# A change to a kernel

A Trainium2 kernel in raw Bass. Each change is traced through the code before it is run; then its result is given, and at the end why.

## The inputs

From the reference program:

~~~python
D_MODEL = 1024
BATCH = 1
SEQ = 256
DEPTH = 2
HEAD_DIM = 64
N_HEADS = D_MODEL // HEAD_DIM
N_HEADS_A = N_HEADS // 2
N_KV_A = N_HEADS_A // 4
N_HEADS_B = N_HEADS - N_HEADS_A
D_FF = 4 * D_MODEL
GRID_W = 64
AXIAL_THETA = 10000.0
ROPE_THETA = 500000.0
ROPE_DIM = HEAD_DIM // 4
BLOCK_Q = 128
DILATED_PATTERNS = ((128, 1), (512, 4), (2048, 16))
NORM_EPS = 1e-6
NEG_INF = -1e30
QA_W = N_HEADS_A * HEAD_DIM
KVA_W = N_KV_A * HEAD_DIM
QB_W = N_HEADS_B * HEAD_DIM
IN_W = QA_W + 2 * KVA_W + 3 * QB_W
MIX_W = QA_W + QB_W
D_MIX = D_MODEL
A_HEADS = (3 * D_MIX) // (8 * HEAD_DIM)
A_WIDTH = A_HEADS * HEAD_DIM
IDX_HEADS = 4
IDX_DIM = HEAD_DIM
DSA_TOPK_MAX = 256
B_HEADS = D_MIX // (4 * HEAD_DIM)
B_QK_DIM = HEAD_DIM // 2
B_WIDTH = B_HEADS * HEAD_DIM
SUBLN_EPS = 1e-5
C_HEADS = A_HEADS
C_WIDTH = C_HEADS * HEAD_DIM
MOBA_BLOCK = 256
MOBA_TOPK = 3
ROPE_FRACTION = 4
MAX_POS_OFFSET = 1024
Q_BLOCK = 128
MOBA_Q_BLOCK = 32
D_FF_2 = 2816
N_EXPERTS = 8
TOP_K_EXPERTS = 2
def setup_inputs(seed=0):
    out = dict(first_inputs(seed))
    for name, value in second_inputs(seed + 1).items():
        if name != "x":
            out[name + "_2"] = value
    return out
def setup_inputs(seed=0):
    import zlib
    import numpy as np
    out = dict(_drawn_inputs(seed))
    spreads = {}
    factors = {'q_norm': 4.516,
     'k_norm': 4.526,
     'out_norm_a': 2.868,
     'out_norm_b': 3.338,
     'diff_lambda_2': 8.0,
     'diff_subln_2': 8.0,
     'b_ada_2': 2.916,
     'g_attn_2': 8.0,
     'g_ffn_2': 7.713,
     'g_final_2': 5.496}
    for name, (base, spread) in spreads.items():
        noise = np.random.default_rng([zlib.crc32(name.encode()), seed]).standard_normal(out[name].shape)
        drawn = base * np.exp(spread * noise) if base else spread * noise
        out[name] = __import__('jax').numpy.asarray(drawn.astype(out[name].dtype))
    for name, factor in factors.items():
        out[name] = (out[name] * factor).astype(out[name].dtype)
    return out
~~~

## The kernel

This version passes the check below. Parts that the changes do not touch are left out, as marked.

~~~python
from contextlib import ExitStack
import itertools
import numpy as np
import concourse.bass as bass
from concourse import mybir
F32 = mybir.dt.float32
F32R = mybir.dt.float32r
I32 = mybir.dt.int32
ALU = mybir.AluOpType
ACT = mybir.ActivationFunctionType
AX = mybir.AxisListType
P = 128
D = 1024
SEQ = 256
TT = SEQ // P
KC = D // P
DEPTH = 2
# ... lines 18 to 51 left out
COL = 512
# ... lines 53 to 69 left out
X_SP, X_PT = 4352, 6400
# ... lines 71 to 155 left out
def build(nc, A, out):
    ctx = ExitStack()
    with ctx:
# ... lines 159 to 186 left out
        att = sb("att", [P, 4, 20, TT])
# ... lines 188 to 195 left out
        ident, ones, before, iota = k_("ident"), k_("ones"), k_("before"), k_("iota")
        def scr(o, n, *shape):
            a = slab[:, S_RAW + o:S_RAW + o + n]
            if len(shape) == 2:
                a = a.rearrange("p (a b) -> p a b", a=shape[0])
            if len(shape) == 3:
                a = a.rearrange("p (a b c) -> p a b c", a=shape[0], b=shape[1])
            return a
# ... lines 204 to 206 left out
        lam = scr(X_LAM, DEPTH * 4 * 32, DEPTH, 4 * 32)
        ang = scr(X_ANG, 4 * TT * 12, 4, TT * 12)
        posf = scr(X_POS, TT)
        lgT = slab[0:NE, S_RAW + X_YE:S_RAW + X_YE + SEQ]
        lams = scr(X_LAMS, 4 * DEPTH)
        wr = scr(X_WR, KC * NE, KC, NE)
        rt = big[:, C_RT:C_RT + 14 * TT * NE].rearrange("p (i t e) -> p i t e", i=14, t=TT)
        prj = big[:, 0:TT * IN2].rearrange("p (t n) -> p t n", t=TT)
        htf = scr(X_HTF, KC * SEQ, KC, SEQ)
        qkT = scr(X_QKT, 17 * SEQ, 17, SEQ)
        bank = [ctx.enter_context(nc.psum_tensor(f"bank{i}", [P, COL], F32)) for i in range(8)]
# ... lines 218 to 237 left out
        sc_done, mx_done, ex_done, nrm_done = sem("sc_done"), sem("mx_done"), sem("ex_done"), sem("nrm_done")
        pta_t, pta_done, ptb_t, ptb_done = sem("pta_t"), sem("pta_done"), sem("ptb_t"), sem("ptb_done")
        av_done, ysq_done, yh_done, yl_done = sem("av_done"), sem("ysq_done"), sem("yh_done"), sem("yl_done")
# ... lines 241 to 289 left out
        UNITS = {l: N1 if l < DEPTH else N2 for l in LAYERS}
        UNIT0 = {l: sum(UNITS[m] for m in LAYERS if m < l) for l in LAYERS}
        ND = B2
        PAIR0 = {l: UNIT0[l] - ND * max(0, l - DEPTH) for l in LAYERS}
        SCALE, SCALE32 = HD ** -0.5, (HD // 2) ** -0.5
        def is_diff(l, u):
            return l >= DEPTH and u < ND
        def pairs_before(l, u):
            return PAIR0[l] + (u if l < DEPTH else max(0, u - ND))
        def chunks(l, u):
            if l < DEPTH:
                return ((0, 2), (1, 3), (4, 6), (5, 7))[u] if u < B1 else (8 + u - B1, 12 + (u - B1) // 2)
            if u < ND:
                return 3 + u // 2, 5 + u // 2
            if u < ND + C2 // 2:
                return 7 + 2 * (u - ND), 8 + 2 * (u - ND)
            return 13 + u - ND - C2 // 2, 16
        def bases(l, u):
            if is_diff(l, u):
                return [(HD * (u % 2) + 32 * s, 32) for s in range(2)]
            return [(HD * s, HD) for s in range(2)]
        def v_columns(l, u):
            if l < DEPTH:
                return [VB1 + HD * (2 * u + s) for s in range(2)] if u < B1 else [VA1 + HD * ((u - B1) // 2)] * 2
            if u < ND:
                return [VB2 + HD * u]
            if u < ND + C2 // 2:
                return [VC2 + HD * (2 * (u - ND) + s) for s in range(2)]
            return [VA2] * 2
        def y_chunk(l, u):
            if l < DEPTH:
                return 4 + u if u < B1 else u - B1
            return 5 + u - ND if u < ND + C2 // 2 else u - ND - C2 // 2
# ... lines 323 to 339 left out
        FA, FB, SC, OB = (4, 5), (6, 7), (0, 1, 2), 3
# ... lines 341 to 345 left out
        ATT2_BANKS, FF2_BANKS = (6, 7, 2, 3), (2, 3, 4, 5)
        GROUPS1, GROUPS2 = 5, 7
        PGE0 = {l: FREE_BANKS + TT * sum(GROUPS1 if m < DEPTH else GROUPS2 for m in LAYERS if m < l) for l in LAYERS}
        ROOTS1, ROOTS2 = 6, 2 * TT + 1
        ROOT_LAST = sum(ROOTS1 if m < DEPTH else ROOTS2 for m in LAYERS) + 2
        ROOT0 = {l: sum(ROOTS1 if m < DEPTH else ROOTS2 for m in LAYERS if m < l) + (l >= DEPTH) for l in LAYERS}
        PARTS = 2 * TT
        PART_SUM = 28
        def splits_before(m):
            return 4 * min(m, 2 * DEPTH) + KC * max(0, m - 2 * DEPTH)
        def att_slot(k):
            return k
        def mlp_slot(k):
            return (k + KC // 2) % KC
        def turned_at(k, banks):
            j = k % (KC // 2)
            return bank[(LOW_BANKS, banks)[k // (KC // 2)][j // 2]][:, (j % 2) * SEQ:(j % 2 + 1) * SEQ]
        STEPS0 = {l: sum(steps(m) for m in LAYERS if m < l) for l in LAYERS}
        def mod_row(l, v):
            return mods[l:l + 1, 2 * v:2 * v + 2, :].rearrange("a r n -> a (r n)").broadcast_to([P, D])
        def mod_columns(l, v):
            return mods[l, 2 * v:2 * v + 4, :].rearrange("r (k p) -> p (r k)", p=P)
        def w_in_of(l):
            return (A["w_in"] if l < DEPTH else A["w_in_2"])[l % DEPTH].rearrange("(k p) n -> p k n", p=P)
        def w_out_of(l):
            return (A["w_out"] if l < DEPTH else A["w_out_2"])[l % DEPTH].rearrange("(k p) n -> p k n", p=P)
        NORMED = TT * 2 * DEPTH
        g_final, y_scaled = big[:, 0:D], big[:, D:2 * D]
        squared = scr(X_HTF, TT * D, TT, D)
        def sp_set(s, u):
            return scr(X_SP + ((2 * u + s) % 4) * COL, COL, TT, SEQ)
        def pt_set(s):
            return scr(X_PT + s * COL, COL)
# ... lines 379 to 385 stand in the diff
                return prj[:, s, IN1:IN1 + SEQ]
            return big[:, C_RT + SEQ * (s - 2):C_RT + SEQ * (s - 1)]
        q_rows = h[:, :, 2 * P:2 * P + HA * HD]
        k_rows = h[:, :, 2 * P + HA * HD:2 * P + (HA + KVA) * HD]
        rope_rows = h[:, :, (A2 + B2) * HD:D]
        yd = h[:, :, A2 * HD:(A2 + B2) * HD]
        nrq = att[:, 0, 0:HA, :]
        row_of = att[:, 2, :, :].rearrange("p a t -> p (a t)")
        g_tables = rowg[:, 0:8 * HD].rearrange("p (a t d) -> p a t d", a=4, t=TT)
        def expert_ring(ring, i, p, t0, loads0, ahead=2):
            done = MT * p + ahead
            ring.t, ring.i, ring.raw, ring.split = t0 + i * (2 * MT) + done, done, MORE_RAW, 3
            ring.at = 0 if isinstance(i, int) and i == 0 and p == 0 and t0 == ring.start else -MORE_RAW
            ring.loads = [c + i * (2 * MT // MORE_RAW) + sum(k % MORE_RAW == s for k in range(done))
                          for s, c in enumerate(loads0)]
        def each_expert(eng, n0, body):
            body(0, 0, n0, True, False)
            with eng.Fori(0, NE // 2 - 1) as i:
                body(i, 1, 2 * i + (n0 + 1), False, False)
                body(i + 1, 0, 2 * i + (n0 + 2), False, False)
            body(NE // 2 - 1, 1, n0 + NE - 1, False, True)
        def expert_steps(eng, ring, step):
            with eng.Fori(0, (MJ - 3) // 2) as jj:
                ring.enter(jj, 6)
                step(2 * jj + 2)
                step(2 * jj + 3)
            ring.leave((MJ - 3) // 2)
            step(MJ - 1)
        def expert_after(t0, loads0):
            return t0 + NE * MT, [c + NE * MT // MORE_RAW for c in loads0]
        def hidden(f, spare=None):
            if spare is None:
                return hid_hi[:, f, :], hid_lo[:, f, :]
# ... lines 419 to 422 left out
        def gate_mul(dve, at, ntt, src, dst, banks):
            for t in range(ntt):
                dve.wait_ge(act_done, at + t + 1)
                dve.tensor_tensor(scr(dst + t * F_GATED, F_GATED), scr(src + t * F_GATED, F_GATED),
# ... lines 427 to 436 left out
        def _(sp):
# ... lines 438 to 471 left out
            def gated(wg, wu, c):
                for a in range(2):
                    def parts(r, a=a):
                        d = r.rearrange("p (k b n) -> p k b n", k=4, b=2)
                        for b, w in enumerate((wg, wu)):
# ... lines 477 to 485 left out
            def ada_piece(l, k, n):
                to = scr(X_ADA + n * PIECE, PIECE)
# ... lines 488 to 491 left out
                sp.dma_start(to.unsqueeze(1), src[:, bass.ds(k, 1), n * PIECE:(n + 1) * PIECE]).then_inc(ada_in[n], 16)
# ... lines 493 to 499 left out
            for l in LAYERS:
                m = l % DEPTH
                for i, (c, n, k0, nk) in enumerate(in_tiles(l)):
# ... lines 503 to 512 left out
                if l < DEPTH:
# ... lines 514 to 533 left out
                    sp.dma_start(scr(X_ADA, COL)[0:NROW, :], A["b_ada_2"][l].rearrange("(r n) -> r n", r=NROW)).then_inc(bias_in, 16)
                    if l == DEPTH - 1:
                        sp.wait_ge(rope_k_done, DEPTH)
                        row(A["final_norm"].rearrange("(a n) -> a n", a=1).broadcast_to([P, D]), nrow)
# ... lines 538 to 555 left out
                else:
                    stage(MORE_RAW)
                    def expert_loads(t0, loads0, n0):
# ... lines 559 to 561 left out
                        def body(i, p, n, first, last):
# ... lines 563 to 575 left out
                            if first and n0 == 0:
                                row(mod_row(m, 5), nrow)
                                sp.wait_ge(av_done, UNIT0[l] + UNITS[l])
                                sp.dma_start(g_final, A["g_final_2"].rearrange("(a n) -> a n", a=1).broadcast_to([P, D])
# ... lines 580 to 598 left out
        def _(pool):
            roots = [0]
            def root(o, n):
                roots[0] += 1
                pool.wait_ge(ms_done, roots[0])
                pool.tensor_tensor(stat[:, 2, o:o + n], stat[:, 1, o:o + n], half[:, 0:1].broadcast_to([P, n]), ALU.pow).then_inc(rstd_done, 1)
# ... lines 605 to 609 left out
            for l in range(DEPTH):
                pool.dma_start(qkg[:, l, 0, :], A["q_norm"][l:l + 1, :].broadcast_to([P, HD])).then_inc(v_in, 16)
                pool.dma_start(qkg[:, l, 1, :], A["k_norm"][l:l + 1, :].broadcast_to([P, HD])).then_inc(v_in, 16)
                pool.dma_start(subg[:, l, :], A["diff_subln_2"][l:l + 1, :].broadcast_to([P, HD])).then_inc(v_in, 16)
                pool.dma_start(lam[:, l, :], A["diff_lambda_2"][l:l + 1].rearrange("a b c -> a (b c)").broadcast_to([P, 4 * 32])
                             ).then_inc(v_in, 16)
            with nc.allow_non_contiguous_dma(reason="256 positions"):
                pool.dma_start(posi[:, :].unsqueeze(2), A["positions_2"].rearrange("a (t p) -> p t a", p=P)).then_inc(v_in, 16)
# ... lines 618 to 634 left out
            def gain_tables(l):
# ... lines 636 to 640 left out
                for i in range(2):
                    g = qkg[:, l, i, :]
                    pool.tensor_tensor(g_tables[:, 2 * i], cos, g.unsqueeze(1).broadcast_to([P, TT, HD]), ALU.mult)
# ... lines 644 to 651 left out
            for l in LAYERS:
# ... lines 653 to 679 left out
                if l < DEPTH:
                    ub = 2 * STEPS0[l]
                    def square(j):
                        for t in range(TT):
                            pool.wait_ge(act_done, ub + j * TT + t + 1)
                            a = scr(X_ACT + t * F_UP, F_UP)
                            pool.tensor_tensor(scr(X_ACT2 + t * F_UP, F_UP), a, a, ALU.mult).then_inc(sq_done, 1)
# ... lines 687 to 692 left out
        def _(dve):
# ... lines 694 to 699 left out
            def link(ins):
                dve.wait_ge(dve_chain, mark(ins))
# ... lines 702 to 754 left out
            def ada_rows(l):
                at = scr(X_ADA, COL)[0:NROW, :]
# ... lines 757 to 778 left out
            def add_gated(c, t):
                at, tmp = x[:, t, c * COL:(c + 1) * COL], scr(X_SP + t * COL, COL)
# ... lines 781 to 830 left out
            def tables():
# ... lines 832 to 842 left out
                p1 = 6.28125
                p2 = float(np.float32(round((2 * np.pi - p1) * 2 ** 21) / 2 ** 21))
                p3 = float(2 * np.pi - p1 - p2)
                for part in (p1, p2, p3):
# ... lines 847 to 876 left out
            def rope_of(v, heads, half_, cos, sin, a, b, signal):
                n = 2 * half_
                a = a.rearrange("p t (h n) -> p t h n", h=heads)
                b = b.rearrange("p t (h n) -> p t h n", h=heads)
                mark(dve.tensor_tensor(a, v[:, :, :, 0:n], cos.unsqueeze(2).broadcast_to([P, TT, heads, n]), ALU.mult))
                for o, i in ((0, half_), (half_, 0)):
                    s = sin[:, :, o:o + half_].unsqueeze(2).broadcast_to([P, TT, heads, half_])
                    mark(dve.tensor_tensor(b[:, :, :, o:o + half_], v[:, :, :, i:i + half_], s, ALU.mult))
# ... lines 885 to 890 left out
            def early(n):
                return [scr(X_SP + i * 2 * COL, TT * n, TT, n) for i in range(2)]
# ... lines 893 to 897 left out
            for l in LAYERS:
                m = l % DEPTH
                U0, NU, T0 = UNIT0[l], UNITS[l], TILE0[l]
# ... lines 901 to 917 left out
                    turn(gated_gain(m, 0), shift_of(m, 0), ATT2_BANKS)
                ring.mark()
                if l:
                    pool_tiles(2 if l < DEPTH else 3)
                if l < DEPTH:
                    lo(width_of(l, 2))
                lo(width_of(l, 3))
                if l == 0:
                    tables()
                def masked_max(u):
                    for s in range(2):
                        j = 2 * u + s
                        dve.wait_ge(sc_done, 2 * (U0 + u) + s + 1)
                        if s == 0 and u >= 2:
                            dve.wait_ge(pta_t, U0 + u - 1)
                        if s == 1 and pairs_before(l, u - 1) > PAIR0[l]:
                            dve.wait_ge(ptb_t, pairs_before(l, u - 1))
                        for t in range(TT):
                            to = sp_set(s, u)[:, t]
                            src = bank[SC[j % 3]][:, t * SEQ:(t + 1) * SEQ]
                            least = att[:, 1, j, t:t + 1]
                            if l < DEPTH and u >= B1:
                                a = 2 * (u - B1) + s
                                dve.tensor_scalar(to, src, nrq[:, a, t:t + 1], -TAKEN, ALU.mult, ALU.min, accum_out=least
                                                  ).then_inc(mx_done, 1)
                            else:
                                if l < DEPTH:
                                    mask = k_("dilated", TT, SEQ)
                                elif u < ND + C2 // 2:
                                    mask = k_("causal", TT, SEQ)
                                else:
                                    mask = scr(X_SELW, TT * SEQ, TT, SEQ)
                                dve.tensor_tensor_reduce(to, src, mask[:, t], -SCALE32 if is_diff(l, u) else -SCALE, -TAKEN,
# ... lines 951 to 969 stand in the diff
                    dve.wait_ge(av_done, U0 + u)
                    dve.tensor_copy(pt_set(1), bank[PT[1]][:, :]).then_inc(ptb_done, 1)
                def y_low(u):
                    k, half_ = y_chunk(l, u), bank[OB][:, (u % 2) * SEQ:(u % 2 + 1) * SEQ]
                    dve.wait_ge(yh_done, pairs_before(l, u) + 1)
                    if l < DEPTH:
                        hi_, lo_ = (hid_hi, hid_lo) if u < B1 else (hT_hi, hT_lo)
                        dve.scalar_tensor_tensor(lo_[:, k % 4, :], half_, gcol[:, G_OUT + KC * m + k:G_OUT + KC * m + k + 1],
                                                 hi_[:, k % 4, :].bitcast(F32), ALU.mult, ALU.subtract).then_inc(yl_done, 1)
                    else:
                        dve.tensor_tensor(hT_lo[:, k, :], half_, hT_hi[:, k, :].bitcast(F32), ALU.subtract).then_inc(yl_done, 1)
                if l < DEPTH:
                    lo(width_of(l, 4))
                    lo(width_of(l, 5))
                    pool_tiles(tiles_in(l) + len(OUT_TILES) - 6)
                    dve.wait_ge(pge_done, PGE0[l] + 2 * TT)
                    pr = [k_("pr_cos", TT, 16), k_("pr_sin", TT, 16)]
                    rope_of(heads_of(QB1, 2 * HB, HD), 2 * HB, 8, *pr, *early(2 * HB * 16), rope_b_done)
                    def squares_of(rows, heads, o, eps_in, scale):
                        link(dve.tensor_reduce(stat[:, 0, o:o + TT * heads].rearrange("p (t h) -> p t h", t=TT),
                                               rows.rearrange("p t (h d) -> p t h d", h=heads), AX.X, ALU.add))
                        dve.tensor_scalar(stat[:, 1, o:o + TT * heads], stat[:, 0, o:o + TT * heads], scale, eps_in,
                                          ALU.mult, ALU.add).then_inc(ms_done, 1)
                        roots[0] += 1
                    def axial_parts(src, heads, i, tmp):
                        v, w = heads_of(src, heads, HD), tmp.rearrange("p t (h d) -> p t h d", h=heads)
                        for t in range(TT):
                            v4 = v[:, t].rearrange("p h (b d) -> p h b d", b=2)
                            w4 = w[:, t].rearrange("p h (b d) -> p h b d", b=2)
                            s4 = g_tables[:, 2 * i + 1, t].rearrange("p (b d) -> p b d", b=2)
                            for o, k in ((0, 16), (16, 0)):
                                s = s4[:, :, o:o + 16].unsqueeze(1).broadcast_to([P, heads, 2, 16])
                                mark(dve.tensor_tensor(w4[:, :, :, o:o + 16], v4[:, :, :, k:k + 16], s, ALU.mult))
                        settle()
                        link(dve.tensor_tensor(v, v, g_tables[:, 2 * i].unsqueeze(2).broadcast_to([P, TT, heads, HD]), ALU.mult))
# ... lines 1005 to 1016 left out
                    def key_rows():
# ... lines 1018 to 1024 left out
                        r = stat[:, 2, 24:24 + KVA * TT].rearrange("p (t i) -> p t i", t=TT).unsqueeze(3)
                        to = h[:, :, 0:2 * P].rearrange("p t (i d n) -> p t i d n", i=KVA, d=2)
                        for d in range(2):
                            ins = dve.tensor_tensor(to[:, :, :, d, :], v, r.broadcast_to([P, TT, KVA, HD]), ALU.mult)
# ... lines 1029 to 1052 left out
                    for n in range(NU + 2):
                        if n < NU:
# ... lines 1055 to 1057 left out
                        if 0 <= n - 1 < NU and not both_by_act(l, n - 1):
                            second_out(n - 1)
                        if n < NU:
                            normalise(n)
                        if 0 <= n - 2 < NU:
# ... lines 1063 to 1075 left out
                else:
# ... lines 1077 to 1087 left out
                    selw = scr(X_SELW, TT * SEQ, TT, SEQ)
                    dve.wait_ge(rope_b_done, l + 1)
                    for i in range(I2):
                        n = idx_done[0] = idx_done[0] + 1
                        r = scr(X_SP, TT * SEQ, TT, SEQ)
# ... lines 1093 to 1096 left out
                        for t in range(TT):
                            w = prj[:, t, WI2 + i:WI2 + i + 1]
                            if i == 0:
                                mark(dve.tensor_tensor(selw[:, t], r[:, t], w.broadcast_to([P, SEQ]), ALU.mult))
# ... lines 1101 to 1113 left out
                            picked[t] = mark(dve.match_replace(selw[:, t], m8, selw[:, t], TAKEN))
                    def finish_picks():
                        settle()
                        link(dve.tensor_scalar(selw, selw, TAKEN / 2, MASKED, ALU.is_gt, ALU.mult))
                        link(dve.tensor_tensor(selw, selw, k_("causal", TT, SEQ), ALU.add))
                    yh4 = yd.rearrange("p t (h d) -> p t h d", h=B2)
                    squared = scr(0, TT * B2 * HD)
                    def diff_squares():
                        dve.wait_ge(av_done, U0 + ND)
                        first = att[:, 3, 0:2 * ND, :].rearrange("p (u s) t -> p s t u", s=2)[:, 0].unsqueeze(3).broadcast_to([P, TT, B2, HD])
                        dve.tensor_tensor(yh4, bank[OB][:, :].rearrange("p (t u n) -> p t u n", t=TT, u=B2), first, ALU.mult
                                          ).then_inc(yd_copied, 1)
                        dve.wait_ge(yd_copied, m + 1)
                        link(dve.tensor_tensor(squared.rearrange("p (t n) -> p t n", t=TT), yd, yd, ALU.mult))
                        o = slice(8, 8 + TT * B2)
                        link(dve.tensor_reduce(stat[:, 0, o], squared.rearrange("p (a n) -> p a n", n=HD), AX.X, ALU.add))
                        dve.tensor_scalar(stat[:, 1, o], stat[:, 0, o], 1.0 / HD, SUB_EPS, ALU.mult, ALU.add).then_inc(ms_done, 1)
                        roots[0] += 1
                    def diff_scale():
                        dve.wait_ge(rstd_done, roots[0])
                        r = stat[:, 2, 8:8 + TT * B2].rearrange("p (t h) -> p t h", t=TT).unsqueeze(3).broadcast_to([P, TT, B2, HD])
                        link(dve.tensor_tensor(yh4, yh4, r, ALU.mult))
                        for t in range(TT):
                            g = subg[:, m, :].unsqueeze(1).broadcast_to([P, B2, HD])
                            dve.tensor_tensor(yh4[:, t], yh4[:, t], g, ALU.mult).then_inc(yd_normed, 1)
                    def diff_low():
                        dve.wait_ge(ydh_done, m + 1)
                        src = bank[4][:, :].rearrange("p (k n) -> p k n", k=2)
                        dve.tensor_tensor(hT_lo[:, 3:5, :], src, hT_hi[:, 3:5, :].bitcast(F32), ALU.subtract).then_inc(ydl_done, 1)
                    def late(heads):
                        a = rope_rows
                        return [a[:, :, i * 192:i * 192 + heads * 16] for i in range(2)]
                    picks = iter(range(4 * (TOPK // 8)))
# ... lines 1147 to 1153 stand in the diff
                            dve.wait_ge(rope_c_done, m + 1)
                            rope_of(heads_of(QA2, A2 + 1, HD), A2 + 1, 8, *r64, *late(A2 + 1), None)
                            doubled(KA2, 0, rope_a_done)
                        if n < NU:
                            normalise(n)
                        if ND <= n - 2 < NU:
                            y_low(n - 2)
                        if n == 2:
                            dve.wait_ge(pge_done, PGE0[l] + 5 * TT)
                            rope_of(heads_of(QC2, 2 * C2, HD), 2 * C2, 8, *r64, *late(2 * C2), rope_c_done)
                        if n == 5:
                            diff_squares()
                        if n < 5:
                            for k in itertools.islice(picks, (10, 10, 4, 4, 4)[n]):
                                pick(k)
                        if n == 4:
                            finish_picks()
                        if n == 6:
                            diff_scale()
                        if n == 7:
                            diff_low()
                    rows_used[0] += 1
                    dve.wait_ge(row_in, 16 * rows_used[0])
                    def add_last(c, t):
                        if c and not t:
                            dve.wait_ge(part_done, PARTS * l + 1)
                        else:
                            dve.wait_ge(w_used, FREE_SPLIT + T0 + tiles_in(l) + 3 + c)
                        add_gated(c, t)
                    cross_gated(add_last, False)
                if l >= DEPTH:
                    ring.stage(3 if l < MOE else MORE_RAW, 3, 1)
                ring.mark()
# ... lines 1187 to 1199 left out
                if l < DEPTH:
                    link(dve.memset(row_of, 0.0))
                    link(dve.memset(row_of[:, NROW - 1:NROW], 1.0))
                    def ada(k, n):
                        acc = big[:, n * PIECE:(n + 1) * PIECE]
                        w = scr(X_ADA + n * PIECE, PIECE)
# ... lines 1206 to 1306 left out
                above, equal = [scr(X_MACT + a * TT * NE * NE, TT * NE * NE, TT, NE, NE) for a in range(2)]
                mine = lg.unsqueeze(3).broadcast_to([P, TT, NE, NE])
                other = lg.unsqueeze(2).broadcast_to([P, TT, NE, NE])
                mark(dve.tensor_tensor(above, other, mine, ALU.is_gt))
                link(dve.tensor_tensor(equal, other, mine, ALU.is_equal))
                link(dve.tensor_tensor(equal, equal, k_("earlier", NE, NE).unsqueeze(1).broadcast_to([P, TT, NE, NE]), ALU.mult))
# ... lines 1313 to 1319 left out
                link(dve.reciprocal(den[:, :, 0:1], den[:, :, 0:1]))
# ... lines 1321 to 1328 left out
                def lists(e, n):
# ... lines 1330 to 1333 left out
                    for t in range(TT):
                        dve.tensor_scalar(scr(X_G + t * P, P), iota, pe_[:, t], None, ALU.is_equal).then_inc(g_done, 1)
# ... lines 1336 to 1455 left out
        def _(act):
# ... lines 1457 to 1471 left out
            for l in range(DEPTH):
                for i, src in enumerate((A["out_norm_a"], A["out_norm_b"])):
# ... lines 1474 to 1477 left out
            def squares():
                for t in range(TT):
                    act.wait_ge(xu_done, updates[0] + t + 1)
                    act.activation(h[:, t, :], x[:, t, :], ACT.Square, accum_out=stat[:, 0, t:t + 1]).then_inc(ss_done, 1)
                updates[0] += TT
            def square_half(c, loaded=False):
                at = PART_SUM + TT * c
                for t in range(TT):
# ... lines 1486 to 1488 left out
                    act.activation(h[:, t, o], x[:, t, o], ACT.Square, accum_out=stat[:, 0, at + t:at + t + 1]).then_inc(ss_done, 1)
# ... lines 1490 to 1514 left out
            def ada_rows(l):
                act.wait_ge(ada_e, l + 1)
                act.dma_start(mods[l], scr(X_ADA, COL)[0:NROW, :]).then_inc(mods_out, 16)
            def ada_columns(l):
                act.wait_ge(mods_out, 16 * (l + 1))
                with nc.allow_non_contiguous_dma(reason="columns of the modulation"):
                    for a, v in enumerate((0, 3)):
                        to = modcol[:, l, 2 * KC * a:2 * KC * (a + 1)]
                        act.dma_start(to.unsqueeze(2), mod_columns(l, v).unsqueeze(2)).then_inc(mods_in[l], 16)
# ... lines 1524 to 1532 left out
            for l in LAYERS:
                m = l % DEPTH
                U0, NU, T0, Q0 = UNIT0[l], UNITS[l], TILE0[l], TURN0[l]
# ... lines 1536 to 1559 left out
                    tables()
                def empty(c, n, banks, used):
                    act.wait_ge(w_used, FREE_SPLIT + T0 + used)
                    if l < DEPTH and used == 2:
                        act.wait_ge(rstd_done, ROOT0[l] + 1)
                    for t in range(TT):
                        by = stat[:, 2, t:t + 1] if l < DEPTH else 1.0
                        act.activation(prj[:, t, c:c + n], bank[banks[t]][:, 0:n], ACT.Copy, scale=by).then_inc(pge_done, 1)
                def square_rows(rows, n, banks):
                    for t in range(TT):
                        act.activation(rows[:, t], bank[banks[t]][:, 0:n], ACT.Square, scale=stat[:, 2, t:t + 1]
                                       ).then_inc(ksq_done, 1)
                def turned_out(*bs):
                    for b in bs:
                        w, k = len(turn_of(l, b)), turn_chunk(l, b)
                        act.wait_ge(qt_done, Q0 + b + 1)
                        src = bank[(TURN_BANK1 if l < DEPTH else TURN_BANK2)[b]][:, 0:w * SEQ].rearrange("p (a n) -> p a n", a=w)
                        act.activation(qkT[:, k:k + w, :], src, ACT.Copy).then_inc(qte_done, 1)
                def soft_exp(u):
                    for s in range(2):
                        j = 2 * u + s
                        for t in range(TT):
                            act.wait_ge(mx_done, 4 * (U0 + u) + 2 * s + t + 1)
                            p = sp_set(s, u)[:, t]
                            act.activation(p, p, ACT.Exp, bias=att[:, 1, j, t:t + 1], scale=-1.0, accum_out=att[:, 2, j, t:t + 1]
                                           ).then_inc(ex_done, 1)
                def first_out(u):
                    act.wait_ge(pta_t, U0 + u + 1)
                    act.wait_ge(av_done, U0 + u)
                    act.activation(pt_set(0), bank[PT[0]][:, :], ACT.Copy).then_inc(pta_done, 1)
                def second_out(u):
                    act.wait_ge(ptb_t, pairs_before(l, u) + 1)
                    act.activation(pt_set(1), bank[PT[1]][:, :], ACT.Copy).then_inc(ptb_done, 1)
                def y_high(u):
# ... lines 1594 to 1603 stand in the diff
                    empty(QB1, COL, FA, 2)
                    hi_of(l, 4, 5)
                    empty(KB1, COL, FB, 4)
                    hi_of(l, 6, 7)
                    if l:
                        ada_columns(l - 1)
                    turned_out(0, 1, 2, 3)
                    empty(QA1, COL, FA, 6)
                    square_rows(q_rows, COL, FA)
# ... lines 1613 to 1623 stand in the diff
                            square_rows(k_rows, KVA * HD, FB)
                            hi_of(l, 8, 9)
                        if n == 1:
                            hi_of(l, 10)
                            empty(VB1, COL, FA, 9)
                        if n == 2:
                            turned_out(4, 5, 6)
                            hi_of(l, 11, 12)
                        if n == 8:
                            hi()
                        if n == 9:
                            hi()
                else:
                    empty(QI2, QB2 - QI2, FA, 2)
                    hi_of(l, 4, 5)
                    empty(QB2, COL, FB, 4)
                    if l == DEPTH:
                        ada_columns(l - 1)
                    turned_out(0, 1)
                    hi_of(l, 6, 7)
                    empty(VB2, B2 * HD, FA, 5)
                    turned_out(2, 3)
                    for n in range(NU + 2):
                        if n == 3:
                            turned_out(4, 5, 6)
                        if n == 4:
# ... lines 1650 to 1658 stand in the diff
                            empty(QC2, C2 * HD, FA, 7)
                            hi_of(l, 9)
                        if n == 1:
                            hi_of(l, 10)
                            empty(KC2, C2 * HD, FA, 9)
                            hi_of(l, 11)
                        if n == 2:
                            empty(QA2, COL, FA, 11)
                            hi_of(l, 12)
                        if n == 3:
                            hi_of(l, 13)
                        if n == 4:
                            hi_of(l, 14)
                        if n == 5:
                            empty(VC2, C2 * HD, FA, 13)
                            hi_of(l, 15)
                        if n == 6:
                            hi_of(l, 16)
                        if n == 7:
                            act.wait_ge(yd_t, m + 1)
                            act.activation(hT_hi[:, 3:5, :], bank[4][:, :].rearrange("p (k n) -> p k n", k=2), ACT.Copy
                                           ).then_inc(ydh_done, 1)
                    ring.stage(3 if l < MOE else MORE_RAW, 3, 1)
                    loads0 = list(ring.loads)
                    hi()
                    hi()
                J = steps(l)
                t0 = ring.start = FF0[l]
                if l < DEPTH:
                    cross(G_NORM2 + KC * m, mlp_slot, MLP_BANKS)
                    act.wait_ge(rstd_done, ROOT0[l] + ROOTS1)
                else:
                    square_halves()
# ... lines 1692 to 1701 left out
                if l < DEPTH:
                    def step(j, more):
# ... lines 1704 to 1707 left out
                        for t in range(TT):
                            act.activation(scr(X_ACT + t * F_UP, F_UP), bank[t][:, :], ACT.Relu, scale=stat[:, 2, t:t + 1]
# ... lines 1710 to 1718 left out
                    for t in range(TT):
                        act.activation(scr(X_ACT + t * F_UP, F_UP), bank[t][:, :], ACT.Relu, scale=stat[:, 2, t:t + 1]
# ... lines 1721 to 1738 left out
                elif l < MOE:
                    def step(j, more):
# ... lines 1741 to 1744 left out
                        for t in range(TT):
                            act.activation(scr(X_ACT + t * F_GATED, F_GATED), bank[t][:, 0:F_GATED], ACT.Silu).then_inc(act_done, 1)
# ... lines 1747 to 1759 left out
                else:
# ... lines 1761 to 1780 left out
                    def experts(t0, loads0, n0):
                        def body(i, p, n, first, last):
                            expert_ring(ring, i, p, t0, loads0)
                            te = t0 + i * (2 * MT) + MT * p
                            def step(j, up, more=True):
# ... lines 1786 to 1788 left out
                                act.activation(scr(X_MACT, F_GATED), bank[0][:, 0:F_GATED], ACT.Silu).then_inc(act_done, 1)
# ... lines 1790 to 1802 left out
                    def finish(turn_):
                        added = 4 * (turn_ * NE + NE - 1) + 1
                        for c in range(2):
                            o = slice(c * COL, (c + 1) * COL)
                            for t in range(TT):
                                at = PART_SUM + TT * c + t
                                act.wait_ge(ma_done, added + 2 * c + t + 1)
                                act.activation(squared[:, t, o], x[:, t, o], ACT.Square, accum_out=stat[:, 0, at:at + 1]
# ... lines 1811 to 1836 left out
        def _(pe):
# ... lines 1838 to 1931 left out
            def turn_hidden(at, ntt, n, src, width_, dst):
                for t in range(ntt):
                    pe.wait_ge(sq_done, at + t + 1)
                    for f in range(n):
                        ins = pe.transpose(dst[t][:, f * P:(f + 1) * P],
                                           scr(src + t * width_ + f * P, P), ident)
# ... lines 1938 to 1940 left out
            for l in LAYERS:
                m = l % DEPTH
                U0, NU, T0, Q0 = UNIT0[l], UNITS[l], TILE0[l], TURN0[l]
# ... lines 1944 to 1959 left out
                def turn_heads(b):
                    to = (TURN_BANK1 if l < DEPTH else TURN_BANK2)[b]
                    for i, (where, c) in enumerate(turn_of(l, b)):
# ... lines 1963 to 1969 left out
                def scores(u):
                    if u:
                        pe.wait_ge(mx_done, 4 * (U0 + u - 1) + 2)
                    q, k = chunks(l, u)
                    for t in range(TT):
                        for s, (base, dims) in enumerate(bases(l, u)):
                            r = slice(base, base + dims)
                            ins = pe.matmul(bank[SC[(2 * u + s) % 3]][:, t * SEQ:(t + 1) * SEQ], qkT[r, q, t * P:(t + 1) * P],
                                            qkT[r, k, :], start=True, stop=True)
                            if t == TT - 1:
                                ins.then_inc(sc_done, 1)
                def turn_scores(u):
                    n0 = 4 * (U0 + u)
                    for s in range(1 if is_diff(l, u) else 2):
                        if s == 0:
                            pe.wait_ge(nrm_done, n0 + (4 if is_diff(l, u) else 2))
                            pe.wait_ge(pta_done, U0 + u)
                        else:
                            pe.wait_ge(nrm_done, n0 + 4)
                            pe.wait_ge(ptb_done, pairs_before(l, u))
                        for k in range(TT):
                            for t in range(TT):
                                o = k * SEQ + t * P
                                ins = pe.transpose(bank[PT[s]][:, o:o + P], sp_set(s, u)[:, t, k * P:(k + 1) * P], ident)
                        ins.then_inc(ptb_t if s else pta_t, 1)
                def values(u):
                    pe.wait_ge(pta_done, U0 + u + 1)
                    vc = v_columns(l, u)
                    if is_diff(l, u):
                        for t in range(TT):
                            for k in range(TT):
                                ins = pe.matmul(bank[OB][:, t * SEQ + HD * u:t * SEQ + HD * (u + 1)],
                                                pt_set(0)[:, k * SEQ + t * P:k * SEQ + (t + 1) * P], prj[:, k, vc[0]:vc[0] + HD],
                                                start=k == 0, stop=k == TT - 1)
                    else:
                        n = pairs_before(l, u)
# ... lines 2006 to 2011 stand in the diff
                            for s in range(2):
                                ins = pe.matmul(bank[OB][HD * s:HD * (s + 1), (u % 2) * SEQ:(u % 2 + 1) * SEQ],
                                                prj[:, k, vc[s]:vc[s] + HD], pt_set(s)[:, k * SEQ:(k + 1) * SEQ],
                                                start=k == 0, stop=k == TT - 1)
                    ins.then_inc(av_done, 1)
                def squares_sum(u0, to):
                    pe.wait_ge(ysq_done, PAIR0[l] + u0 + 4)
                    pe.wait_ge(masks_in, 16)
                    for t in range(TT):
                        for i in range(4):
                            ins = pe.matmul(bank[to][:, t:t + 1], y_square(u0 + i)[:, t * P:(t + 1) * P], ones[:, 0:1],
                                            start=i == 0, stop=i == 3)
                    ins.then_inc(ys_done, 1)
                def out_tile(i, to, first, last):
                    a = OUT_TILES[i][1]
                    def left(k, t):
                        if l < DEPTH and a:
                            s = slice(t * P, (t + 1) * P)
                            return hid_hi[:, k - 4, s], hid_lo[:, k - 4, s]
                        return lhs(k, t)
                    rows_of(banks_of(to), left, COL, 4 * a, 4, first, last)
                def out_last(to, between, first):
                    q = next_low()
                    for t in range(TT):
                        for k in range(4):
                            s = slice(k * COL, (k + 1) * COL)
                            ins = product(bank[to[t]][:, :], *lhs(k, t), w_hi[:, q, s], w_lo[:, q, s], first and k == 0, k == 3)
                        if t:
                            ins.then_inc(w_used, 1)
                        else:
                            ins.then_inc(part_done, 1)
                            between()
                in_tile(0, FA, True)
# ... lines 2045 to 2047 left out
                if l < DEPTH:
# ... lines 2049 to 2054 left out
                    for n in range(NU + 2):
# ... lines 2056 to 2059 left out
                        if n < NU:
                            scores(n)
                        if 0 <= n - 1 < NU:
# ... lines 2063 to 2088 left out
                        if n == 8:
                            pe.wait_ge(mx_done, 4 * (U0 + NU))
                            out_tile(1, SC, True, True)
                    squares_sum(B1, SC[2])
                    pe.wait_ge(yl_done, PAIR0[l] + NU)
# ... lines 2094 to 2097 left out
                else:
# ... lines 2099 to 2115 left out
                    for n in range(NU + 2):
                        if n < 3:
                            pe.wait_ge(ixe_done, I2 * m + min(n + 2, I2))
                        if n == ND:
                            chunks_in(7)
                        if n < NU:
# ... lines 2122 to 2131 left out
                        if 0 <= n - 1 < NU:
# ... lines 2133 to 2136 left out
                        if n >= 2:
                            if n == ND + 2:
# ... lines 2139 to 2166 left out
                    pe.wait_ge(mx_done, 4 * (U0 + NU))
                    out_tile(1, PT, True, False)
                    pe.wait_ge(yl_done, PAIR0[l] + NU - ND)
# ... lines 2170 to 2247 left out
                def gather(n):
# ... lines 2249 to 2255 left out
                    for k in range(KC):
                        for t in range(TT):
                            ins = pe.matmul(bank[4 + k // 4][:, (k % 4) * P:(k % 4 + 1) * P], h[:, t, k * P:(k + 1) * P],
                                            scr(X_G + t * P, P), start=t == 0, stop=t == TT - 1)
                    ins.then_inc(ga_done, 1)
                    for t in range(TT):
                        ins = pe.transpose(bank[6][:, t * P:(t + 1) * P], scr(X_G + t * P, P), ident)
# ... lines 2263 to 2350 left out
~~~

## The check

Each version is built for the chip and then run in the instruction-level simulator with its race detector on. The run must end, and the outputs must be finite and agree with the reference within bounds. A version can fail by a data race, a semaphore race, a deadlock, NaN or inf, wrong values, a read of memory that it has not written, or a refusal by the build. The simulator fills memory that was never written with NaN and refuses most reads of bytes that still belong to an earlier tile.

## Change 1, to the kernel above

~~~diff
--- before.py
+++ after.py
@@ -379,7 +379,7 @@
         def dup(t, o):
             return h[:, t, o:o + HD]
         def both_by_act(l, u):
-            return l < DEPTH and u >= 2
+            return u >= 2 if l < DEPTH else u > ND
         def y_square(u):
             s = u % 4
             if s < 2:
@@ -951,19 +951,20 @@
                                                          ALU.add, ALU.min, least).then_inc(mx_done, 1)
                 def normalise(u):
                     r = att[:, 3, 2 * u:2 * u + 2, :]
-                    dve.wait_ge(ex_done, 4 * (U0 + u + 1))
-                    link(dve.reciprocal(r, att[:, 2, 2 * u:2 * u + 2, :]))
                     p0, p1 = sp_set(0, u), sp_set(1, u)
                     if is_diff(l, u):
+                        dve.wait_ge(ex_done, 4 * (U0 + u + 1))
+                        link(dve.reciprocal(r, att[:, 2, 2 * u:2 * u + 2, :]))
                         link(dve.scalar_tensor_tensor(r[:, 1, :], r[:, 1, :], nlam[:, m:m + 1], att[:, 2, 2 * u, :],
                                                       ALU.mult, ALU.mult))
                         for t in range(TT):
                             dve.scalar_tensor_tensor(p0[:, t], p1[:, t], r[:, 1, t:t + 1], p0[:, t], ALU.mult, ALU.add
                                                      ).then_inc(nrm_done, 2)
                     else:
-                        both = scr(X_SP + ((2 * u) % 4) * COL, 2 * COL, 2 * TT, SEQ)
-                        dve.tensor_tensor(both, both, r.rearrange("p s t -> p (s t)").unsqueeze(2).broadcast_to([P, 2 * TT, SEQ]),
-                                          ALU.mult).then_inc(nrm_done, 4)
+                        for s, p in enumerate((p0, p1)):
+                            dve.wait_ge(ex_done, 4 * (U0 + u) + 2 * s + 2)
+                            link(dve.reciprocal(r[:, s, :], att[:, 2, 2 * u + s, :]))
+                            dve.tensor_tensor(p, p, r[:, s, :].unsqueeze(2).broadcast_to([P, TT, SEQ]), ALU.mult).then_inc(nrm_done, 2)
                 def second_out(u):
                     k = pairs_before(l, u)
                     dve.wait_ge(ptb_t, k + 1)
@@ -1147,7 +1148,7 @@
                     for n in range(NU + 2):
                         if n < NU:
                             masked_max(n)
-                        if 0 <= n - 1 < NU and not is_diff(l, n - 1):
+                        if 0 <= n - 1 < NU and not is_diff(l, n - 1) and not both_by_act(l, n - 1):
                             second_out(n - 1)
                         if n == 3:
                             dve.wait_ge(pge_done, PGE0[l] + 6 * TT)
@@ -1594,10 +1595,10 @@
                     k, half_ = y_chunk(l, u), bank[OB][:, (u % 2) * SEQ:(u % 2 + 1) * SEQ]
                     act.wait_ge(av_done, U0 + u + 1)
                     if l < DEPTH:
-                        act.activation(y_square(u), half_, ACT.Square).then_inc(ysq_done, 1)
                         to = hid_hi if u < B1 else hT_hi
                         act.activation(to[:, k % 4, :], half_, ACT.Copy, scale=gcol[:, G_OUT + KC * m + k:G_OUT + KC * m + k + 1]
                                        ).then_inc(yh_done, 1)
+                        act.activation(y_square(u), half_, ACT.Square).then_inc(ysq_done, 1)
                     else:
                         act.activation(hT_hi[:, k, :], half_, ACT.Copy).then_inc(yh_done, 1)
                 if l < DEPTH:
@@ -1613,11 +1614,13 @@
                     for n in range(NU + 2):
                         if n < NU:
                             soft_exp(n)
+                        if 0 <= n - 2 < NU and n < NU:
+                            y_high(n - 2)
                         if 0 <= n - 1 < NU:
                             first_out(n - 1)
                             if both_by_act(l, n - 1):
                                 second_out(n - 1)
-                        if 0 <= n - 2 < NU:
+                        if n >= NU:
                             y_high(n - 2)
                         if n == 0:
                             empty(KA1, 2 * P, FB, 7)
@@ -1650,9 +1653,13 @@
                             turned_out(7, 8)
                         if n < NU:
                             soft_exp(n)
+                        if ND <= n - 2 < NU and n < NU:
+                            y_high(n - 2)
                         if 0 <= n - 1 < NU:
                             first_out(n - 1)
-                        if ND <= n - 2 < NU:
+                            if both_by_act(l, n - 1):
+                                second_out(n - 1)
+                        if n >= NU:
                             y_high(n - 2)
                         if n == 0:
                             hi_of(l, 8)
@@ -2006,6 +2013,8 @@
                         pe.wait_ge(ptb_done, n + 1)
                         if n > PAIR0[l]:
                             pe.wait_ge(yl_done, n)
+                            if l < DEPTH:
+                                pe.wait_ge(ysq_done, n)
                         elif l >= DEPTH:
                             pe.wait_ge(yd_copied, m + 1)
                         for k in range(TT):
~~~

### Trace

1. The hunks in order.
- H1: `both_by_act` becomes true for late layers (l >= DEPTH) when u > ND.
- H2: DVE `normalise` splits the non-diff branch per s. It touches `att[:,3]`, `att[:,2]`, `sp_set`, `ex_done`, `nrm_done`.
- H3: DVE late loop skips `second_out` where `both_by_act`. It touches `pt_set(1)`, `bank[PT[1]]`, `ptb_t`, `ptb_done`, `av_done`.
- H4: ACT `y_high` puts the Copy (`yh_done`) before the Square (`ysq_done`). Both read `bank[OB]`.
- H5: ACT early loop moves `y_high(n-2)` before `first_out(n-1)` for n < NU.
- H6: the same move in the ACT late loop, plus ACT `second_out`.
- H7: PE `values` gains `pe.wait_ge(ysq_done, n)` for l < DEPTH.

2. H2, counts. `soft_exp` increments `ex_done` in the order (s0,t0), (s0,t1), (s1,t0), (s1,t1). With n0 = 4(U0+u), s=0 waits for n0+2 and s=1 for n0+4, which cover exactly the rows read. `nrm_done` rises by 2 and then 2, the same total of 4. PE waits `n0 + 2` for s=0 and `n0 + 4` for s=1; both values are reached at an increment. `link` separates the reciprocal from the multiply. `r[:, s, :]` is [P, TT], broadcast to [P, TT, SEQ], matching `sp_set`. All operands are SBUF. While DVE scales set s=0, ACT writes set s=1 and `att[:,2,2u+1]`, which are disjoint bytes. Closed.

3. H1/H3/H6, producers of `ptb_done` in a late layer. With k0 = PAIR0[l], unit ND is copied by DVE (count k0+1), and units ND+1 onward by ACT. Can ACT's increment overtake DVE's? ACT's copy of unit ND+1 waits `ptb_t >= k0+2`. PE issues that transpose only after `pe.wait_ge(ptb_done, pairs_before(l, u))` = k0+1. So the increments are ordered, and totals are unchanged. Diff units have u < ND, so ACT's `second_out` never copies them.

4. ACT `second_out(u)` has no `av_done` wait. Can it overwrite `pt_set(1)` while `values(u-1)` reads it? It follows `first_out(u)`, which holds `act.wait_ge(av_done, U0 + u)`, the completion of `values(u-1)`. That also orders it after DVE's earlier write of `pt_set(1)`, since `values(ND)` waited on `ptb_done`. ScalarE may read PSUM. `bank[PT[1]]` is next written after the `ptb_done` wait.

5. H3 removes two DVE waits for u > ND: `ptb_t >= k+1` and `av_done >= U0+u`. What relied on them?
- `masked_max(u)` overwrites the sets of unit u-2 and carries its own waits: `pta_t >= U0+u-1` and `ptb_t >= pairs_before(l, u-1)`. For u = ND+3 the second is k0+2, the transpose of unit ND+1. Closed.
- `diff_squares` waits `av_done >= U0+ND` itself.
- `y_low` waits `yh_done`, which follows `av_done`.
- The `rope_of` calls write `prj` query/key columns and `rope_rows` behind `pge_done` and `rope_c_done`. The call at n == 2 lost nothing when ND >= 1, since the first dropped wait is at n = ND+2. From `yd` filling one bank as TT*B2*HD = 512, ND = 4, so the first dropped wait is at n = 6. After that come only `diff_scale` (`rstd_done`), `diff_low` (`ydh_done`) and `add_last`.
- `add_gated` writes `scr(X_SP + t*COL)` behind `w_used` or `part_done`, raised by PE matmuls later than the last transposes. The loop's last `y_low` also implies the last `av_done`.

6. H4, the bank conflict. `y_low(u)` waits `yh_done >= pairs_before(l,u)+1` and then reads `half_ = bank[OB][:, (u % 2)*SEQ : ...]`. Before the change `yh_done` came from ACT's last read of bank 3. Now it comes from the Copy, and the Square reads the same `half_` afterwards. Run l=0, u=0: ACT copies `bank[3][:,0:256]`, `yh_done` = 1. ACT then starts the Square on `bank[3][:,0:256]`, with no wait. DVE is released at `yh_done >= 1` and reads `bank[3][:,0:256]` over all 128 partitions. Does anything order DVE after the Square? `y_low` shows only the one wait, and `ysq_done` is waited on only by PE, in H7 and `squares_sum`.

7. Could a preceding DVE wait imply it? The DVE early loop runs `normalise(n)` before the `n - 2` block. That waits `ex_done` up to 4(U0+n+1), raised by `soft_exp(n)`, which ACT issues before `y_high(n-2)`. `second_out(n-1)` on DVE waits only on PE semaphores: `av_done >= U0+n-1` is `values(n-2)`, which precedes the Square. The body of the `n - 2` block, lines 1063 to 1075, is left out, and the diff does not touch it. On the printed lines, the ACT Square read and the DVE read of bank 3 are unordered for every early unit, u = 0 to NU-1. The Trainium skill, page "PSUM — Partial Sum Buffer", states that two different engines on one bank and quadrant collide, a ScalarE read with a VectorE read included, and that colliding readers get wrong data. This is an open bank conflict.

8. H7, the PE side. `values(u)` writes bank 3 after `yl_done >= n`. Since `yl_done` no longer implies the previous Square, the `ysq_done >= n` wait is needed. For l < DEPTH, n = PAIR0[l]+u, and `ysq_done` counts one per early unit, matching `PAIR0[l] + u0 + 4` in `squares_sum`. At u=1, n=1 is the Square of unit 0. PE against ACT is closed; ACT against DVE is not affected.

9. H5/H6, deadlock? `y_high(n-2)` waits `av_done >= U0+n-1`, the value `first_out(n-1)` already waited for. `values(n-2)` needs `pta_done` and `ptb_done` of unit n-2, copied in trip n-1, and `yl_done` and `ysq_done` of unit n-3, from trip n-1. None needs `first_out(n-1)`. Trips n = NU and NU+1 run `y_high(NU-2)` and `y_high(NU-1)` after the copies, as before, so each unit is handled once. `values(NU-1)` needs the Square of NU-2, issued in trip NU, which needs only `values(NU-2)`. No cycle.

10. H5, `y_square(u)` reuse every four units. The write in trip n moves ahead of `first_out(n-1)`'s wait `pta_t >= U0+n`. Unit 4's Square overwrites slot 0, which `squares_sum(0, ...)` reads. It is now guarded by `av_done >= U0+5` and the earlier trips' waits. The placing of that call in the PE loop and any ACT wait on it are left out, so this stays unresolved.

11. Weighing. Steps 2 to 5, 8 and 9 close on quoted waits. Steps 6 and 7 show a missing order in every early unit, first met at layer 0, unit 0, where both engines are released by the same Copy. Wrong values would only follow from it. Step 10 would come later and is also a race. The forecast is a PSUM bank conflict on `bank[OB]` between the ACT Square and DVE `y_low`.

Verdict before the run: it fails with a data race (chance of passing: 30 in 100).

### Result

The version failed with a data race.

~~~text
PsumBankConflict: PSUM bank conflict (core 0): DVE READ(bank3) and the earlier Activation READ(bank3) both use PSUM bank 3, partitions 0-31, and nothing orders them: the earlier instruction is Activation instruction #69 and engine DVE is only synchronized with Activation instructions through #68.
Prior Instruction I-5406 : ACT Activation out=[dt.float32@big_set+2304:[[6144, 128], [1, 256]]] in=[dt.float32@bank3_set:[[512, 128], [1, 256]], 0, 1, 0] func=ActivationFunctionType.Square  update:S[ysq_done]++1
Current Instruction I-2458 : DVE TensorScalarPtr wait:S[yh_done]>=1 out=[dt.float32r@hid_lo_set:[[1024, 128], [1, 256]]] in=[dt.float32@bank3_set:[[512, 128], [1, 256]], dt.float32@gcol_set+36:[[88, 128], [1, 1]], dt.float32@hid_hi_set:[[1024, 128], [1, 256]]] op0=AluOpType.mult reverse0=False op1=AluOpType.subtract reverse1=False apply_transpose=False is_tensor_scalar_addr=False is_scalar_tensor_tensor=True is_tensor_tensor_scan=False negate_second_output=False  update:S[yl_done]++1
~~~

## Trying a fix

Steps 6 and 7 found this fault. `I-5406` is `y_high`'s Square of `bank[OB]`, Activation #69; `I-2458` is `y_low(0)`, released by the Copy's `yh_done` at 1, through #68. DVE must also wait for the Square, so `y_low` needs `ysq_done`; that keeps the new order.

~~~diff
--- before.py
+++ after.py
@@ -975,4 +975,5 @@
                     dve.wait_ge(yh_done, pairs_before(l, u) + 1)
                     if l < DEPTH:
+                        dve.wait_ge(ysq_done, pairs_before(l, u) + 1)
                         hi_, lo_ = (hid_hi, hid_lo) if u < B1 else (hT_hi, hT_lo)
                         dve.scalar_tensor_tensor(lo_[:, k % 4, :], half_, gcol[:, G_OUT + KC * m + k:G_OUT + KC * m + k + 1],
~~~

The Square of unit u raises `ysq_done` to `PAIR0[l] + u + 1`, the count DVE now awaits, so its read of bank 3 follows both ACT reads. The Square follows the Copy with no wait between, so no cycle arises. Late layers keep their single Copy. The remaining risk is a race the first one hid, in the moved `y_high` or the late `second_out`; their printed waits appear sufficient, which favours a pass. Chance of passing: 84 in 100.

The patched version passed the check.

The run confirms that waiting for `ysq_done` in `y_low` cures the fault, though the patched version was not run on a chip. Copy still comes before Square, but the only printed wait on `yh_done` is in `y_low`, which in the early layers now waits for both, so the early signal frees no printed work. The change's `pe.wait_ge(ysq_done, n)` in `values` repeats what `yl_done` now implies and could be dropped.

## Why change 1 failed

The deciding rule is in the Trainium skill, page "PSUM — Partial Sum Buffer": two engines must not touch one bank and quadrant at once, and two reads count. Before the change the Copy was ACT's last read of the bank, so `yh_done` covered the Square. A chip would be harmed whenever the reads overlap (not run): the same page says the collision raises an error status and readers mostly get wrong data.

The trace in hindsight. Step 6 decided it. Step 7 rested partly on left-out DVE lines, and the message bore it out. Step 5's "After that come only" leaves out `normalise`, which also runs after the dropped waits and is covered by its own `ex_done` wait. Step 5 inferred ND = 4 from the 512-column bank, not a printed constant, and leaned on left-out `add_gated` lines. Step 10's doubt about `y_square` reuse rested on left-out lines; the patched version keeps the moved `y_high` and passes the simulator's race check, so that doubt was no detected fault. The patched version also keeps the changes of steps 2 to 5 and 9.

To carry over. When two instructions of one engine that use a PSUM bank are reordered, check that the semaphores another engine waits on before touching the same bank and quadrant still cover the last of them; two reads from different engines collide too if they use one bank and quadrant at the same time.
